# A change to a kernel

A Trainium2 kernel in raw Bass for eight cores. Each change is traced through the code before it is run; then its result is given, and at the end why.

## The inputs

From the reference program:

~~~python
D_MODEL = 1024
BATCH = 16
SEQ = 2048
DEPTH = 1
CHUNK = 64
CONV_CH = D_MODEL
CONV_WIDTH = 31
RET_HEADS = 4
RET_DK = D_MODEL // RET_HEADS
RET_DV = 2 * RET_DK
RET_QK = RET_HEADS * RET_DK
RET_V = RET_HEADS * RET_DV
FFN_HIDDEN = 2816
FFN_CONV_WIDTH = 3
PLE_DIM = 256
ROPE_BASE = 10000.0
LN_EPS = 1e-5
DEEPNORM_ALPHA = (2.0 * DEPTH) ** 0.25
DEEPNORM_BETA = (8.0 * DEPTH) ** -0.25
SPLIT_IDX = (
    CONV_CH,
    2 * CONV_CH,
    2 * CONV_CH + RET_QK,
    2 * CONV_CH + 2 * RET_QK,
    2 * CONV_CH + 2 * RET_QK + RET_V,
    2 * CONV_CH + 2 * RET_QK + 2 * RET_V,
    2 * CONV_CH + 2 * RET_QK + 2 * RET_V + D_MODEL,
)
IN_COLS = 2 * CONV_CH + 2 * RET_QK + 2 * RET_V + 2 * D_MODEL
def setup_inputs(seed: int = 0) -> dict:
    key = jax.random.key(seed)
    ks = jax.random.split(key, 32)
    f32 = jnp.float32
    L = DEPTH
    x = jax.random.normal(ks[0], (BATCH, SEQ, D_MODEL), f32)
    offsets = jax.random.randint(ks[1], (BATCH, 1), 0, 64) * CHUNK
    positions = (offsets + jnp.arange(SEQ, dtype=jnp.int32)[None, :]).astype(jnp.int32)
    p = jax.random.normal(ks[2], (DEPTH, BATCH, SEQ, PLE_DIM), f32)
    beta = DEEPNORM_BETA
    def gain(k, shape):
        return 1.0 + 0.05 * jax.random.normal(k, shape, f32)
    def small(k, shape):
        return 0.02 * jax.random.normal(k, shape, f32)
    return {
        'x': x,
        'positions': positions,
        'p': p,
        'ln0_g': gain(ks[3], (D_MODEL,)),
        'ln0_b': small(ks[4], (D_MODEL,)),
        'w_in': jax.random.normal(ks[5], (L, D_MODEL, IN_COLS), f32) * D_MODEL ** -0.5,
        'b_gate': small(ks[6], (L, 2, D_MODEL)),
        'conv_dw_w': jax.random.normal(ks[7], (L, CONV_WIDTH, CONV_CH), f32) * CONV_WIDTH ** -0.5,
        'conv_dw_b': small(ks[8], (L, CONV_CH)),
        'conv_ln_g': gain(ks[9], (L, CONV_CH)),
        'conv_ln_b': small(ks[10], (L, CONV_CH)),
        'w_conv_o': _xavier(ks[11], (L, CONV_CH, D_MODEL), beta),
        'b_conv_o': small(ks[12], (L, D_MODEL)),
        'ret_gn_g': gain(ks[13], (L, RET_HEADS, RET_DV)),
        'w_ret_o': _xavier(ks[14], (L, RET_V, D_MODEL), beta),
        'w_out': _xavier(ks[15], (L, D_MODEL, D_MODEL), beta),
        'ln1_g': gain(ks[16], (L, D_MODEL)),
        'ln1_b': small(ks[17], (L, D_MODEL)),
        'w_ffn_up': _xavier(ks[18], (L, D_MODEL, 2 * FFN_HIDDEN), beta),
        'ffn_dw_w': jax.random.normal(ks[19], (L, FFN_CONV_WIDTH, 2 * FFN_HIDDEN), f32) * FFN_CONV_WIDTH ** -0.5,
        'ffn_dw_b': small(ks[20], (L, 2 * FFN_HIDDEN)),
        'w_ffn_down': _xavier(ks[21], (L, FFN_HIDDEN, D_MODEL), beta),
        'w_ple': _xavier(ks[22], (L, PLE_DIM, D_MODEL), beta),
        'w_ple_gate': jax.random.normal(ks[23], (L, D_MODEL, D_MODEL), f32) * D_MODEL ** -0.5,
        'b_ple_gate': small(ks[24], (L, D_MODEL)),
        'ln2_g': gain(ks[25], (L, D_MODEL)),
        'ln2_b': small(ks[26], (L, D_MODEL)),
    }
~~~

## The kernel

This version passes the check below. Parts that the changes do not touch are left out, as marked.

~~~python
import contextlib
import numpy as np
import concourse.bass as bass
import concourse.mybir as mybir
from concourse.bass_utils import run_bass_kernel_spmd
F32 = mybir.dt.float32
BF16 = mybir.dt.bfloat16
I32 = mybir.dt.int32
AF = mybir.ActivationFunctionType
ALU = mybir.AluOpType
NCORES = 8
D = 1024
SEQ = 2048
TB = 512
NBLK = 8
TOK = 4096
H = 4
# ... lines 18 to 20 left out
NSLOT = 6
# ... lines 22 to 40 left out
NW = len(WALL)
# ... lines 42 to 46 left out
    for i, key in enumerate(WALL):
# ... lines 48 to 116 left out
    P = np.zeros((128, NP), np.float32)
# ... lines 118 to 140 left out
class Ring:
# ... lines 142 to 147 left out
    def take(self, key):
        assert key not in self.at, key
        self.at[key] = (self.count % self.n, self.count // self.n)
        self.count += 1
    def slot(self, key):
# ... lines 153 to 156 left out
    def freed(self, key):
        s, turn = self.at[key]
        return self.frees[s], turn + 1
# ... lines 160 to 164 left out
    def full_sem(self, key):
        return self.fulls[self.at[key][0]]
    def free_sem(self, key):
        return self.frees[self.at[key][0]]
def build_nc(nblk=NBLK):
# ... lines 170 to 179 left out
    wb_d = nc.dram_tensor("weights_bf", [NW, 128, 2048], BF16).ap()
# ... lines 181 to 184 left out
    with contextlib.ExitStack() as st:
# ... lines 186 to 189 left out
        def sem(name):
            return st.enter_context(nc.semaphore(name))
# ... lines 192 to 196 left out
        ONB = sb("ONB", [128, 128], BF16)
# ... lines 198 to 200 left out
        SF = sb("SF", [128, H, 2, 512], F32)
        WR = sb("WR", [128, NSLOT, 2048], BF16)
        BB = sb("BB", [128, 8, TB], BF16)
        XFS = sb("XFS", [128, 10240], BF16)
        UM = sb("UM", [128, 8 * 544], BF16)
        UH = sb("UH", [128, 8, 30], BF16)
        CS = sb("CS", [128, 2, TB], F32)
        RET = sb("RET", [128, 23296], BF16)
        Y32 = sb("Y32", [128, 8, TB], F32)
        FR = sb("FR", [128, 8, TB], F32)
# ... lines 211 to 222 left out
        U = UM[:].rearrange("p (f t) -> p f t", f=8)
# ... lines 224 to 237 left out
        A2 = FR[:].rearrange("p (s a) t -> p s a t", s=4)
        FRB = FR[:].rearrange("p a t -> p (a t)").bitcast(BF16)
        TH = T[:].rearrange("p t c -> p (t c)").bitcast(BF16)
        YBS = [FRB[:, 0:4096].rearrange("p (f t) -> p f t", f=8), TH[:, 0:4096].rearrange("p (f t) -> p f t", f=8)]
# ... lines 242 to 254 stand in the diff
        assert len(STAGE) == NW
# ... lines 256 to 261 stand in the diff
        COS = CS[:, 0, :]
        SIN = CS[:, 1, :]
        def pc(name, f=None, n=1):
            o, w = PCOLS[name]
            if f is None:
                return PAR[:, o:o + w]
            return PAR[:, o + f:o + f + n]
        def lnc(kind, tt, c, n=1):
            o = 128 + kind * 64 + tt * 16 + c
# ... lines 271 to 274 left out
        P = Ring(nc, st, "ps", 8)
        def bank(key):
            return PS[P.slot(key)]
        def bankb(key):
            return PS[P.slot(key)][:].bitcast(BF16)
        c_par, c_mk, c_id = sem("par_here"), sem("mask_here"), sem("ident_here")
        ones_made, cw_made, cw_kept = sem("ones_made"), sem("conv_weights_made"), sem("conv_weights_kept")
        negh_made, id4_made = sem("negh_made"), sem("id4_made")
        st_here = {r: sem("stage_here_" + r) for r in REGION}
        act_cast, dve_cast = sem("act_cast"), sem("dve_cast")
        w_kept = [sem("w_kept%d" % i) for i in range(NSLOT)]
        w_full = [sem("w_full%d" % i) for i in range(NSLOT)]
        dn_used = sem("dn_used")
        x0_here = [sem("x0_here%d" % i) for i in range(4)]
        x_here = [sem("x_here%d" % i) for i in range(4)]
        h_gone = [sem("h_gone%d" % i) for i in range(4)]
        r_here = [sem("res_here%d" % i) for i in range(4)]
        o_gone = [sem("o_gone%d" % i) for i in range(4)]
        pos_here, p_here = sem("pos_here"), sem("p_here")
        gv_here, bv_here = sem("gv_here"), sem("bv_here")
        l_var = [sem("ln%d_var" % i) for i in range(3)]
        l_rs = [sem("ln%d_rstd" % i) for i in range(3)]
        l_norm = [sem("ln%d_norm" % i) for i in range(3)]
        h_made, xb_made, xb1_made, h1_made, o_made = sem("h_made"), sem("xb_made"), sem("xb1_made"), sem("h1_made"), sem("o_made")
        b1_mul = sem("ln1_scaled")
        e_made, e_gone = sem("end_made"), sem("end_gone")
        r_arg, r_cs = sem("rope_arg"), sem("rope_cs")
# ... lines 302 to 310 stand in the diff
        f_corr, f_acc, f_conv, f_silu, f_hid = sem("ffn_halo"), sem("ffn_acc"), sem("ffn_conv"), sem("ffn_silu"), sem("ffn_hid")
        g_tanh, t_add = sem("pgate_tanh"), sem("ple_add")
        v_step, p_step = sem("dve_step"), sem("pool_step")
# ... lines 314 to 317 left out
        def nonfirst(b):
            return sum(1 for i in range(b) if not first(i))
        GSEQ, BSEQ = [("g0", 0)], [("b0", 0)]
        for b in range(nblk):
            if b > 0 and b + 1 < nblk:
# ... lines 323 to 334 left out
        wslot = []
        wturn = []
        wprev = []
        staged = []
# ... lines 339 to 344 left out
        def stage_user(i):
            return max((k for k in range(i) if STAGE[k] == STAGE[i]), default=None)
        def by_dve(k):
            return JOBS[k][0] == 0 and WALL[JOBS[k][1]][0] == "uv"
        def cast_done(k):
            n = sum(1 for j in range(k + 1) if by_dve(j) == by_dve(k))
            return (dve_cast if by_dve(k) else act_cast), n
        def written_back(k):
            return JOBS[k][0] == 1 or JOBS[k][1] not in LATER
# ... lines 354 to 360 left out
        def _(pe):
            def take(key):
                P.take(key)
                if P.turn(key):
                    pe.wait_ge(*P.before(key))
                return PS[P.slot(key)]
# ... lines 367 to 388 left out
            def pair(b, name, i, X, keys):
                W = chunk(b, (name, i), 8, keys[1])
                for q in range(2):
                    bk = take(keys[q])
                    mm8(bk[:], W, slice(q * 128, (q + 1) * 128), X).then_inc(P.full_sem(keys[q]), 1)
            def xt(b):
                for tt in range(4):
# ... lines 396 to 401 left out
                    ins.then_inc(P.full_sem(key), 1)
            def h1t(b, tt):
# ... lines 404 to 409 left out
                ins.then_inc(P.full_sem(key), 1)
            def conv_first(b):
                for tt in range(4):
                    pe.wait_ge(*P.freed(("xt", b, tt)))
# ... lines 414 to 428 left out
            def conv(b):
                for f in range(8):
                    key = ("dw", b, f)
# ... lines 432 to 434 left out
                    elif f % 2 == 0:
                        W = chunk(b, ("cw", f // 2), 64, ("dw", b, f + 1))
                    if f % 4 == 0:
                        if b == 0:
                            pe.wait_ge(ur0_here[f // 4], 256)
                        else:
                            pe.wait_ge(ur_here[f // 4], 256 * b)
                    bk = take(key)
                    for kq in range(8):
                        for g in range(4):
                            ins = pe.matmul(bk[32 * g:32 * g + 32, :], lhsT=W[:, (f % 2) * 32 + g * 8 + kq, :],
# ... lines 446 to 452 stand in the diff
                    bk = take(key)
                    for f in range(8):
                        ins = pe.matmul(bk[:], lhsT=ONB[:], rhs=X[:, f, :], start=f == 0, stop=f == 7)
                    ins.then_inc(P.full_sem(key), 1)
# ... lines 457 to 459 left out
            def head_vg(b, h, part):
                W = [chunk(b, ("vg"[part], h, kq), 4, ("vg", b, h, part, 3)) for kq in range(2)]
                for tt in range(4):
# ... lines 463 to 465 left out
                    bk = take(key)
                    for kt in range(8):
                        ins = pe.matmul(bk[:], lhsT=BB[:, kt, tt * 128:(tt + 1) * 128], rhs=W[kt // 4][:, kt % 4, :],
                                        start=kt == 0, stop=kt == 7)
                    ins.then_inc(P.full_sem(key), 1)
            def scores(b, h):
# ... lines 472 to 479 left out
                ins.then_inc(P.full_sem(key), 1)
                for c in range(2):
                    key = ("sc", b, h, c)
                    bk = take(key)
# ... lines 484 to 488 left out
                    ins.then_inc(P.full_sem(key), 1)
            def sums(b, h, c):
                n = 4 * b + h
                if c == 0:
                    pe.wait_ge(*P.freed(("kt", b, h)))
                    pe.wait_ge(*P.freed(("vg", b, h, 0, 3)))
                for d in range(0 if c == 1 and last(b) else 2):
                    key = ("pk", b, h, c, d)
                    bk = take(key)
# ... lines 498 to 500 left out
                    ins.then_inc(P.full_sem(key), 1)
                pe.wait_ge(*P.freed(("sc", b, h, c)))
# ... lines 503 to 505 left out
                elif inter:
                    pe.wait_ge(sb0_made, 2 * (4 * nonfirst(b) + h) + 2)
                for it in range(2):
                    tt = 2 * c + it
                    key = ("y", b, h, tt)
                    bk = take(key)
# ... lines 512 to 532 left out
            def gate_co(b, mp):
                Wg = chunk(b, ("ga", mp), 8, ("ga", b, 2 * mp + 1))
                Wc = chunk(b, ("co", mp), 8, ("co", b, 2 * mp + 1))
                for q in range(2):
                    m = 2 * mp + q
                    cols = slice(q * 128, (q + 1) * 128)
                    bk = take(("ga", b, m))
# ... lines 540 to 542 left out
                    bk = take(("co", b, m))
# ... lines 544 to 550 left out
            for b in range(nblk):
# ... lines 552 to 581 left out
                for m in range(8):
                    key = ("ro", b, m)
                    W = chunk(b, ("ro", m), 16, key)
                    bk = take(key)
                    for kt in range(16):
                        ins = pe.matmul(bk[:], lhsT=W[:, kt, :], rhs=RTT[:, kt, :], start=kt == 0, stop=kt == 15)
                    ins.then_inc(P.full_sem(key), 1)
# ... lines 589 to 591 left out
                for tt in range(4):
                    for half in range(2):
# ... lines 594 to 599 left out
                        bk = take(key)
# ... lines 601 to 603 left out
                        ins.then_inc(P.full_sem(key), 1)
# ... lines 605 to 609 left out
                for tt in range(4):
                    pe.wait_ge(*P.freed(("h1t", b, tt)))
                for jp in range(11):
                    Wu = [chunk(b, (("ug", "uv")[part], jp), 8, ("up", b, jp * 2 + 1, part)) for part in range(2)]
                    for q in range(2):
                        for part in range(2):
                            key = ("up", b, jp * 2 + q, part)
                            bk = take(key)
                            mm8(bk[:], Wu[part], slice(q * 128, (q + 1) * 128), BA).then_inc(P.full_sem(key), 1)
# ... lines 619 to 627 left out
                ins.then_inc(P.full_sem(key), 1)
                Wp = chunk(b, ("ple",), 2, ("pp", b, 1, 3))
                for half in range(2):
                    W = [chunk(b, ("pg", half, kq), 4, ("pg", b, half, 3)) for kq in range(2)]
                    for tt in range(4):
                        tok = slice(tt * 128, (tt + 1) * 128)
                        key = ("pg", b, half, tt)
                        bk = take(key)
                        for kt in range(8):
                            ins = pe.matmul(bk[:], lhsT=BA[:, kt, tok], rhs=W[kt // 4][:, kt % 4, :], start=kt == 0, stop=kt == 7)
                        ins.then_inc(P.full_sem(key), 1)
                        if half == 0 and tt == 0:
                            pe.wait_ge(*P.freed(("pt", b)))
                        key = ("pp", b, half, tt)
                        bk = take(key)
# ... lines 643 to 650 stand in the diff
                        W = {}
                        for tt in range(4):
                            for c in range(6):
                                if tt == 0:
                                    W[c] = chunk(b, ("dn", half, c), 4, keys[3])
                                    pe.wait_ge(f_hid, NJ * (b + 1))
                                if c == 0:
                                    bk = take(keys[tt])
                                for k in range(4 if c < 5 else 2):
                                    j = 4 * c + k
                                    ins = pe.matmul(bk[:], lhsT=HID[:, j, tt * 128:(tt + 1) * 128], rhs=W[c][:, k, :], start=j == 0, stop=j == NJ - 1)
                            ins.then_inc(P.full_sem(keys[tt]), 1)
                        break
                    for c in range(6):
# ... lines 665 to 667 left out
                        if c == 0:
                            bks = [take(k) for k in keys]
                        pe.wait_ge(f_hid, NJ * b + 4 * c + nj)
                        for tt in range(4):
# ... lines 672 to 674 left out
                            if c == 5:
                                ins.then_inc(P.full_sem(keys[tt]), 1)
# ... lines 677 to 682 left out
        def slot_free(eng, n):
            p = wprev[n]
            if p is None:
                return
            last = wlast[p]
            if last[0] is dn_used:
# ... lines 689 to 691 left out
            if p in staged and written_back(staged.index(p)):
                eng.wait_ge(*kept(staged.index(p)))
        @block.scalar
        def _(act):
            def cast(b, i):
                if (b, i) not in JOBS:
                    return
                k = JOBS.index((b, i))
                assert not by_dve(k)
# ... lines 701 to 706 stand in the diff
                               scale=lnc(kind, tt, 14)).then_inc(l_norm[kind], 1)
            def xt_out(b, tt):
                key = ("xt", b, tt)
# ... lines 710 to 717 left out
            def conv_gate(b, f):
                key = ("cg", b, f)
                act.wait_ge(*P.full(key))
                if f >= 4:
                    act.wait_ge(*P.freed(("cv", b, f - 4)))
# ... lines 723 to 725 left out
            def conv_out(b, f):
# ... lines 727 to 730 left out
                act.activation(out=Y32[:, f, :], in_=bank(key)[:], func=AF.Identity, bias=pc("cdb", f)).then_inc(c_y, 1)
# ... lines 732 to 734 left out
                act.activation(out=SQS[b == 0][:, f, :], in_=bank(key)[:], func=AF.Square, bias=pc("cdb", f)).then_inc(P.free_sem(key), 1)
# ... lines 736 to 740 left out
            def conv_silu(b):
                act.preload_act_table_set("sqrt_and_others")
                act.wait_ge(*P.freed(("e", b)))
                act.activation(out=ST[:, 1, :], in_=ST[:, 1, :], func=AF.Sqrt, bias=pc("eps", 0)).then_inc(ln_sd, 1)
                act.preload_act_table_set("silu_and_others")
                for f in range(8):
                    act.wait_ge(c_norm, 8 * b + f + 1)
                    act.activation(out=BA[:, f, :], in_=Y32[:, f, :], func=AF.Silu, bias=pc("clb", f), scale=pc("clg", f)).then_inc(c_silu, 1)
# ... lines 749 to 754 left out
            def state_start(b, h):
# ... lines 756 to 761 left out
                for d in range(2):
                    act.wait_ge(*P.freed(("pk", b - 1, h, 1, d)))
                    act.activation(out=SBF[:, 0, d, :], in_=SF[:, h, d, :], func=AF.Copy).then_inc(sb0_made, 1)
# ... lines 765 to 833 left out
            for b in range(nblk):
# ... lines 835 to 915 left out
                if not first(b):
                    act.wait_ge(f_corr, nonfirst(b) + 1)
# ... lines 918 to 940 left out
                if b == 0:
                    act.wait_ge(*cast_done(79))
                if b + 1 < nblk:
# ... lines 944 to 949 left out
                act.activation(out=PT[:], in_=bankb(key).rearrange("p (k t) -> p k t", k=2), func=AF.Copy).then_inc(P.free_sem(key), 1)
                cast(b, 81)
                cast(b, 82)
# ... lines 953 to 959 stand in the diff
                    if i == 7:
                        for k in range(84, 89):
                            cast(b, k)
                if b + 1 < nblk:
# ... lines 964 to 966 left out
        def _(dve):
            done = [0]
            def step(ins):
                ins.then_inc(v_step, 1)
                done[0] += 1
            def settle():
                dve.wait_ge(v_step, done[0])
            def tt2(out, in0, in1, op):
                return dve.tensor_tensor(out=out, in0=in0, in1=in1, op=op)
            def stt(out, in0, scalar, in1, op0, op1):
                return dve.scalar_tensor_tensor(out=out, in0=in0, scalar=scalar, in1=in1, op0=op0, op1=op1)
            def stats(kind, b, tt):
# ... lines 979 to 981 left out
                dve.bn_aggr(out=lnc(kind, tt, 12, 2), in_=lnc(kind, tt, 0, 12)).then_inc(l_var[kind], 1)
# ... lines 983 to 988 left out
            def x0_gain(tt):
                dve.wait_ge(*gv_at("g0", 0))
                dve.wait_ge(l_var[0], tt + 1)
                step(stt(T[:, tt, :], T[:, tt, :], lnc(0, tt, 12), GV[:], ALU.subtract, ALU.mult))
            def x0_cast(tt):
                settle()
                dve.wait_ge(*bv_at("b0", 0))
                dve.wait_ge(l_rs[0], tt + 1)
                stt(XB[:, tt, :], T[:, tt, :], lnc(0, tt, 14), BV[:], ALU.mult, ALU.add).then_inc(xb_made, 1)
            def x_cast(b, tt):
                dve.wait_ge(*h_at(b, tt))
                dve.tensor_copy(out=XB[:, tt, :], in_=T[:, tt, :]).then_inc(xb_made, 1)
            def u_halo(b):
                dve.memset(U[:, :, 542:544], 0.0)
# ... lines 1003 to 1009 stand in the diff
                dve.wait_ge(*P.full(key))
                dve.wait_ge(*P.freed(("cg", b, f)))
                stt(U[:, f, 30:542], FC[:, f % 4, :], 1.0, bank(key)[:], ALU.add, ALU.mult).then_inc(P.free_sem(key), 1)
# ... lines 1013 to 1019 stand in the diff
                slot_free(dve, staged[i])
                dve.tensor_copy(out=WR[:, wslot[staged[i]], :], in_=stage_of(i)).then_inc(dve_cast, 1)
            def conv_yb(b, f):
                if b == 0 and f == 0:
                    for tt in range(4):
                        dve.wait_ge(h_gone[tt], 16)
                dve.wait_ge(c_y, 8 * b + f + 1)
                dve.tensor_copy(out=YBS[b == 0][:, f, :], in_=Y32[:, f, :]).then_inc(yb_made, 1)
            def conv_var(b):
                ke, km = ("e", b), ("m", b)
                dve.wait_ge(*P.full(ke))
                dve.wait_ge(*P.freed(km))
                tt2(ST[:, 1, :], bank(ke)[:], ST[:, 1, :], ALU.subtract).then_inc(P.free_sem(ke), 1)
            def conv_norm(b):
                for f in range(8):
                    step(tt2(Y32[:, f, :], Y32[:, f, :], ST[:, 0, :], ALU.subtract))
# ... lines 1036 to 1039 left out
                for f in range(8):
                    tt2(Y32[:, f, :], Y32[:, f, :], ST[:, 1, :], ALU.mult).then_inc(c_norm, 1)
            def rope_arg(b):
# ... lines 1043 to 1052 left out
                for which in range(2):
# ... lines 1054 to 1069 left out
                    stt(src, cs, float(2 * np.pi), src, ALU.mult, ALU.add).then_inc(r_arg, 1)
# ... lines 1071 to 1188 left out
            for b in range(nblk):
# ... lines 1190 to 1230 left out
                for m in range(8):
# ... lines 1232 to 1238 left out
                    stt(FC[:, 2 + m % 2, :], FR[:, m, :], 1.0, bank(key)[:], ALU.add, ALU.mult).then_inc(P.free_sem(key), 1)
                    dve.wait_ge(*P.freed(key))
                    tt2(MIX[:, m, :], FC[:, 2 + m % 2, :], Y32[:, m, :], ALU.add).then_inc(mix_made, 1)
# ... lines 1242 to 1274 left out
                else:
# ... lines 1276 to 1278 left out
                    settle()
                    step(tt2(CORR[:, :, :, 0], CORR[:, :, :, 0], CORR[:, :, :, 1], ALU.add))
                    settle()
                    tt2(CORR[:, :, :, 1], ZV[:, :, :, 1], FW[:, :, :, 0], ALU.mult).then_inc(f_corr, 1)
                    dve.wait_ge(f_corr, nonfirst(b) + 1)
                for j in range(NJ):
# ... lines 1285 to 1288 left out
                    for part in range(2):
                        dve.wait_ge(f_acc, 44 * b + 2 * j + part + 1)
                        step(stt(A[:, part, 1:512], bank(keys[part])[:, 0:511], w1[part], A[:, part, 1:512], ALU.mult, ALU.add))
                    for part in range(2):
                        settle()
                        stt(A[:, part, 2:512], bank(keys[part])[:, 0:510], w0[part], A[:, part, 2:512], ALU.mult, ALU.add).then_inc(P.free_sem(keys[part]), 1)
                    dve.wait_ge(*P.freed(keys[0]))
                    dve.wait_ge(*P.freed(keys[1]))
# ... lines 1297 to 1305 stand in the diff
                    dve.wait_ge(*P.full(key))
                    if i == 0:
                        dve.wait_ge(*gv_at("bpg", b))
                    if i >= 4:
                        dve.wait_ge(t_add, 8 * b + i - 3)
                    tt2(FC[:, i % 4, :], bank(key)[:], GV[:, half * 512:half * 512 + 512], ALU.add).then_inc(P.free_sem(key), 1)
                def ple(i):
# ... lines 1313 to 1317 left out
                    stt(FC[:, i % 4, :], FC[:, i % 4, :], 1.0, bank(key)[:], ALU.add, ALU.mult).then_inc(P.free_sem(key), 1)
                    dve.wait_ge(*P.freed(key))
                    dve.wait_ge(h1_made, 4 * b + tt + 1)
                    stt(T[:, tt, hs], FC[:, i % 4, :], float(0.5 / ALPHA), T[:, tt, hs], ALU.mult, ALU.add).then_inc(t_add, 1)
                for i in range(8):
# ... lines 1323 to 1329 stand in the diff
                    conv_norm(b + 1)
                    rope_arg(b + 1)
                dn_out(b, 0)
                if b + 1 < nblk:
                    dn_out(b, 1)
            b = nblk - 1
            for tt in range(4):
                dve.wait_ge(*P.freed(("dn", b, 0, tt)))
                step(dve.bn_stats(out=lnc(2, tt, 0, 6), in_=T[:, tt, 0:512]))
            dve.wait_ge(*gv_at("g2", b))
            dve.wait_ge(*bv_at("b2", b))
            for tt in range(4):
# ... lines 1342 to 1344 left out
                stt(T[:, tt, 512:1024], bank(key)[:], float(1.0 / ALPHA), T[:, tt, 512:1024], ALU.mult, ALU.add).then_inc(P.free_sem(key), 1)
                dve.wait_ge(*P.freed(key))
                step(dve.bn_stats(out=lnc(2, tt, 6, 6), in_=T[:, tt, 512:1024]))
# ... lines 1348 to 1353 left out
                for half in range(2):
                    hs = slice(half * 512, half * 512 + 512)
                    stt(T[:, tt, hs], T[:, tt, hs], lnc(2, tt, 14), BV[:, hs], ALU.mult, ALU.add).then_inc(e_made, 1)
        @block.gpsimd
        def _(pool):
            done = [0]
            def step(ins):
                ins.then_inc(p_step, 1)
                done[0] += 1
            def settle():
                pool.wait_ge(p_step, done[0])
            def tt2(out, in0, in1, op):
                return pool.tensor_tensor(out=out, in0=in0, in1=in1, op=op)
            def rstd(kind, b, tt):
                pool.wait_ge(l_var[kind], 4 * b + tt + 1)
# ... lines 1369 to 1374 left out
                pool.tensor_scalar(out=lnc(kind, tt, 15), in0=lnc(kind, tt, 12), scalar1=-1.0, scalar2=r, op0=ALU.mult,
                                   op1=ALU.mult).then_inc(l_rs[kind], 1)
            def y_rstd(b, h, c):
                n = 4 * b + h
                pool.wait_ge(y_var, 4 * n + 2 * c + 2)
                if n >= 2:
                    m = n - 2
                    pool.wait_ge(*P.freed(("y", m // 4, m % 4, 2 * c + 1)))
# ... lines 1383 to 1392 left out
            def rotated(b, h, which):
# ... lines 1394 to 1396 left out
                tt2(dst[:, 0, :], FC[:, 0, :], FC[:, 1, :], ALU.subtract).then_inc(qk_made, 1)
                pool.wait_ge(*P.freed(("qk", b, h, which, 0)))
                tt2(dst[:, 1, :], FC[:, 2, :], FC[:, 3, :], ALU.add).then_inc(qk_made, 1)
# ... lines 1400 to 1405 left out
            def rows(b, tt):
                r0 = b * TB + tt * 128
                return slice(r0, r0 + 128)
            def h_make(b, tt):
# ... lines 1410 to 1414 left out
                tt2(T[:, tt, :], T[:, tt, :], BV[:], ALU.add).then_inc(h_made, 1)
# ... lines 1416 to 1419 left out
            def out_make(b, tt):
# ... lines 1421 to 1423 left out
                step(tt2(T[:, tt, :], T[:, tt, :], GV[:], ALU.mult))
                settle()
                tt2(T[:, tt, :], T[:, tt, :], BV[:], ALU.add).then_inc(o_made, 1)
# ... lines 1427 to 1430 left out
            def x_load(b, tt):
                if b == 1:
                    pool.wait_ge(h_gone[tt], 16)
                    pool.wait_ge(xb_made, tt + 1)
                    pool.wait_ge(*cast_done(19 + tt // 2))
                else:
                    pool.wait_ge(o_gone[tt], 16 * (b - 1))
                pool.dma_start(out=T[:, tt, :], in_=x_d[rows(b, tt), :]).then_inc(x_here[tt], 16)
            def ga_plus(b, m):
# ... lines 1440 to 1445 stand in the diff
            pool.dma_start(out=IDB[:], in_=id_d).then_inc(c_id, 16)
            pool.memset(NEGH[:], -0.5).then_inc(negh_made, 1)
            load_g("g0")
# ... lines 1449 to 1454 left out
            for q in range(4):
                n = slice(64 * q, 64 * q + 64)
                tt2(CWB[:, n, :], ID4[:].unsqueeze(1).broadcast_to([128, 64, 32]),
                    pc("cdw", 64 * q, 64).unsqueeze(2).broadcast_to([128, 64, 32]), ALU.mult).then_inc(cw_made, 1)
            for tt in range(4):
                pool.wait_ge(xb_made, tt + 1)
                step(pool.tensor_scalar(out=T[:, tt, :], in0=T[:, tt, :], scalar1=lnc(0, tt, 14), scalar2=1.0, op0=ALU.mult, op1=ALU.mult))
                settle()
                tt2(T[:, tt, :], T[:, tt, :], BV[:], ALU.add).then_inc(h_made, 1)
                h_store(0, tt)
            pool.wait_ge(halo_u, 1)
            pool.wait_ge(*cast_done(6))
            for k in range(32):
                if k % 16 == 0:
                    pool.wait_ge(*P.freed(("cv", 0, 3 + 4 * (k // 16))))
                half, g, tap = k // 16, k // 4 % 4, k % 4
                pool.dma_start(out=UR[half][32 * tap:32 * tap + 32, :, g, :],
                               in_=U[32 * g:32 * g + 32, 4 * half:4 * half + 4, tap:tap + 540]).then_inc(ur0_here[half], 16)
            for b in range(nblk):
                nxt = b + 1 < nblk
# ... lines 1475 to 1525 left out
                if nxt:
# ... lines 1527 to 1537 left out
                load_g("bpg")
                load_b("b2")
                pool.wait_ge(c_norm, 8 * (b + 1))
                pool.dma_start(out=PL, in_=p_d[b * TB:(b + 1) * TB, :].rearrange("(t p) c -> p t c", p=128)).then_inc(p_here, 16)
# ... lines 1542 to 1547 stand in the diff
                rstd(2, nblk - 1, tt)
            for tt in range(4):
                pool.wait_ge(o_gone[tt], 16 * (nblk - 1))
        @block.sync
        def _(sp):
            def shift_copy(b, i):
                if i == 0:
                    sp.wait_ge(halo_u, b + 1)
                    if b == 1:
                        sp.wait_ge(*cast_done(57))
                        sp.wait_ge(*cast_done(56))
                    sp.wait_ge(*P.full(("h1t", b - 1, 3)))
                if i % 16 == 0:
                    sp.wait_ge(*P.freed(("cv", b, 3 + 4 * (i // 16))))
                half, g, tap = i // 16, i // 4 % 4, i % 4
                sp.dma_start(out=UR[half][32 * tap:32 * tap + 32, :, g, :],
                             in_=U[32 * g:32 * g + 32, 4 * half:4 * half + 4, tap:tap + 540]).then_inc(ur_here[half], 16)
            def stage_load(k):
                again, i = JOBS[k]
# ... lines 1567 to 1573 stand in the diff
                    sp.wait_ge(*P.full(("e", 0)))
                if k == NW:
                    sp.wait_ge(*P.full(("e", 1)))
                    sp.wait_ge(c_silu, 16)
                if k in (22, 23):
                    sp.wait_ge(c_silu, 8)
                if k == 36:
                    sp.wait_ge(*P.full(("dw", 0, 7)))
                if k in (46, 47) or (again and 44 <= i < 56):
                    sp.wait_ge(*P.freed(("rt", again, 3, 1)))
                if k in (58, 59):
                    sp.wait_ge(mix_made, 8)
                if again and 79 <= i < 80:
                    sp.wait_ge(*P.freed(("wo", 1, 3, 1)))
                if k == 80 or (again and i > 80):
                    for half in range(2):
                        sp.wait_ge(ur_here[half], 256 * (again + 1))
# ... lines 1591 to 1602 stand in the diff
                    if b + 1 < nblk:
                        sp.wait_ge(h_gone[tt], 16 * (b + 2))
                        sp.wait_ge(xb_made, 4 * (b + 1) + tt + 1)
                    else:
                        sp.wait_ge(o_gone[tt], 16 * b)
                    r0 = b * TB + tt * 128
                    sp.dma_start(out=T[:, tt, :], in_=hs_d[r0:r0 + 128, :]).then_inc(r_here[tt], 16)
# ... lines 1610 to 1615 left out
                sp.dma_start(out=T[:, tt, :], in_=x_d[tt * 128:(tt + 1) * 128, :]).then_inc(x0_here[tt], 16)
            for tt in range(4):
                sp.wait_ge(x0_here[tt], 16)
            for i in range(7):
# ... lines 1620 to 1628 stand in the diff
                if wturn[n] is not None and name not in seen:
                    seen.add(name)
                    first_read.add((b, name))
            for n, (b, name) in enumerate(wq):
                s = wslot[n]
                if name == ("ro", 3):
                    residual(b)
                if name[0] in ("ug", "uv") and name[1] >= 3 and b + 1 < nblk:
# ... lines 1637 to 1639 left out
                if name == ("ple",) and b + 1 < nblk:
                    pos_load(b + 1)
                if wturn[n] is None:
                    i = staged.index(n)
# ... lines 1644 to 1654 stand in the diff
                        sp.dma_start(out=cw_d.rearrange("n p c -> p n c"), in_=FRB.rearrange("p (n c) -> p n c", n=4)).then_inc(cw_kept, 16)
                    continue
                if n < staged[NW - 1]:
                    ahead = sum(1 for k in staged if k < n) + (2 if name[0] in ("cg", "cv") else 1)
# ... lines 1659 to 1667 stand in the diff
                else:
                    i = WIDX[name]
                    src = wb_d[i]
# ... lines 1671 to 1673 left out
                sp.dma_start(out=WR[:, s, 0:sz], in_=src[:, 0:sz]).then_inc(w_full[s], 16)
            for tt in range(4):
                for half in range(2):
                    r0 = (nblk - 1) * TB + tt * 128
                    hs = slice(half * 512, half * 512 + 512)
                    sp.wait_ge(e_made, 2 * tt + half + 1)
                    sp.dma_start(out=out_d[r0:r0 + 128, hs], in_=T[:, tt, hs]).then_inc(e_gone, 16)
# ... lines 1681 to 1685 left out
    P, mk = _pack_params(inp)
# ... lines 1687 to 1714 left out
~~~

## The check

Each version is built for the chip and then run in the instruction-level simulator with its race detector on. The run must end, and the outputs must be finite and agree with the reference within bounds. A version can fail by a data race, a semaphore race, a deadlock, NaN or inf, wrong values, a read of memory that it has not written, or a refusal by the build. The simulator fills memory that was never written with NaN and refuses most reads of bytes that still belong to an earlier tile.

## Change 1, to the kernel above

~~~diff
--- before.py
+++ after.py
@@ -242,13 +242,14 @@
         SQS = [FRB[:, 4096:8192].rearrange("p (f t) -> p f t", f=8), TH[:, 4096:8192].rearrange("p (f t) -> p f t", f=8)]
         REGION = {
             "t0": T[:, 0:2, :].rearrange("p t c -> p (t c)"), "t1": T[:, 2:4, :].rearrange("p t c -> p (t c)"),
+            "s2": SF[:, 0:2, :, :].rearrange("p h d e -> p (h d e)"),
             "s": SF[:, 2:4, :, :].rearrange("p h d e -> p (h d e)"),
             "r0": RET[:, 0:4096].bitcast(F32), "r1": RET[:, 4096:8192].bitcast(F32),
             "ra": RET[:, 11264:15360].bitcast(F32), "rb": RET[:, 15360:19456].bitcast(F32),
             "f0": FR[:, 0:4, :].rearrange("p a t -> p (a t)"), "f1": FR[:, 4:8, :].rearrange("p a t -> p (a t)"),
             "y0": Y32[:, 0:4, :].rearrange("p a t -> p (a t)"), "y1": Y32[:, 4:8, :].rearrange("p a t -> p (a t)"),
             "u": UM[:, 0:4096].bitcast(F32), "x": XFS[:, 0:4096].bitcast(F32)}
-        STAGE = ("s y0 y1 r0 r1 ra rb s y0 y1 r0 r1 s y0 f0 f1 r0 r1 s t0 t1 r1 y0 y1 f0 f1 s r1 y0 y1 f0 f1 "
+        STAGE = ("s y0 y1 r0 r1 ra rb s y0 y1 r0 r1 s y0 s2 u r0 r1 s t0 t1 r1 y0 y1 f0 f1 s r1 y0 y1 f0 f1 "
                  "y0 y1 f0 f1 u f0 f1 u f0 f1 u f0 f1 u ra rb u ra rb ra rb ra rb ra "
                  "rb ra y0 y1 y0 y1 y0 y1 y0 y1 y0 y1 y0 y1 y0 y1 y0 y1 y0 y1 y0 y1 "
                  "y0 y1 u ra rb x u ra rb x u ra rb x u ra rb").split()
@@ -256,6 +257,8 @@
         LATER = []
         JOBS = [(0, i) for i in range(NW)]
         assert len(STAGE) == len(JOBS)
+        YS, QS = FR[:, 0, :], FR[:, 1, :]
+        YSB, QSB = FRB[:, 2048:2560], FRB[:, 2560:3072]
         CWB = FRB.rearrange("p (n c) -> p n c", c=32)
         PL = ST[:, 0, :].bitcast(BF16).rearrange("p (t c) -> p t c", t=4)
         ZH = ZHT[:, :].rearrange("p (c t) -> p c t", c=44)
@@ -302,9 +305,11 @@
         rot_m, qk_made = sem("rot_mul"), sem("qk_made")
         sb0_made, sb1_made = sem("state_start_bf"), sem("state_mid_bf")
         y_var, y_rs, rb_made = sem("y_var"), sem("y_rstd"), sem("rb_made")
+        u_kept = sem("conv_halo_kept")
         cg_made, halo_u = sem("cg_tanh"), sem("halo_u")
         ur0_here = [sem("ur0_here%d" % i) for i in range(2)]
         ur_here = [sem("ur_here%d" % i) for i in range(2)]
+        ys_made, qs_made = sem("conv_y_sum"), sem("conv_square_sum")
         c_y, yb_made = sem("conv_y"), sem("conv_yb")
         ln_sd, ln_rs, c_norm, c_silu = sem("cln_sd"), sem("cln_rs"), sem("conv_norm"), sem("conv_silu")
         ta_made, tp_made, tb_made, mix_made = sem("ga_tanh"), sem("ga_plus"), sem("gb_tanh"), sem("mix_made")
@@ -446,7 +451,15 @@
                                             rhs=UR[f // 4][:, f % 4, g, 4 * kq:4 * kq + 512], start=kq == 0, stop=kq == 7)
                     ins.then_inc(P.full_sem(key), 1)
             def conv_stats(b):
-                pe.wait_ge(yb_made, 8 * (b + 1))
+                if b > 0:
+                    pe.wait_ge(ys_made, b)
+                    pe.wait_ge(qs_made, b)
+                    for kind, X in (("m", YSB), ("e", QSB)):
+                        key = (kind, b)
+                        bk = take(key)
+                        pe.matmul(bk[:], lhsT=ONB[:], rhs=X, start=True, stop=True).then_inc(P.full_sem(key), 1)
+                    return
+                pe.wait_ge(yb_made, 8)
                 pe.wait_ge(*P.freed(("dw", b, 7)))
                 for kind, X in (("m", YBS[b == 0]), ("e", SQS[b == 0])):
                     key = (kind, b)
@@ -643,8 +656,8 @@
                         for k in range(2):
                             ins = pe.matmul(bk[:], lhsT=PT[:, k, tok], rhs=Wp[:, k, half * 512:(half + 1) * 512], start=k == 0, stop=k == 1)
                         ins.then_inc(P.full_sem(key), 1)
-                    if half == 0 and b + 1 < nblk:
-                        conv_stats(b + 1)
+                        if half == 1 and tt == 1 and b + 1 < nblk:
+                            conv_stats(b + 1)
                 for half in range(2):
                     keys = [("dn", b, half, tt) for tt in range(4)]
                     if half == 1 and b == nblk - 1:
@@ -701,6 +714,15 @@
                 act.wait_ge(*stage_full(k))
                 slot_free(act, staged[k])
                 act.activation(out=WR[:, wslot[staged[k]], :], in_=stage_of(k), func=AF.Copy).then_inc(act_cast, 1)
+                if k > 0 and by_dve(k - 1):
+                    write_back(k - 1)
+                write_back(k)
+            def write_back(k):
+                if not written_back(k):
+                    return
+                slot = wslot[staged[k]]
+                act.wait_ge(*cast_done(k))
+                act.dma_start(out=wb_d[JOBS[k][1]], in_=WR[:, slot, :]).then_inc(w_kept[slot], 16)
             def normalise(kind, b, tt):
                 act.wait_ge(l_rs[kind], 4 * b + tt + 1)
                 act.activation(out=T[:, tt, :], in_=T[:, tt, :], func=AF.Identity, bias=lnc(kind, tt, 15),
@@ -953,7 +975,7 @@
                 for i in range(8):
                     act.wait_ge(*P.freed(("pg", b, i // 4, i % 4)))
                     act.activation(out=FC[:, i % 4, :], in_=FC[:, i % 4, :], func=AF.Tanh, scale=0.5).then_inc(g_tanh, 1)
-                    if i == 3 and b + 1 < nblk:
+                    if i == 5 and b + 1 < nblk:
                         conv_mean(b + 1)
                     if i == 3:
                         cast(b, 83)
@@ -1003,7 +1025,7 @@
                 if first(b):
                     dve.memset(U[:, :, 0:30], 0.0).then_inc(halo_u, 1)
                 else:
-                    settle()
+                    dve.wait_ge(u_kept, nonfirst(b) + 1)
                     dve.tensor_copy(out=U[:, :, 0:30], in_=UH[:]).then_inc(halo_u, 1)
             def conv_val(b, f):
                 key = ("cv", b, f)
@@ -1013,7 +1035,7 @@
             def u_keep(b):
                 if b + 1 < nblk and not first(b + 1):
                     dve.wait_ge(*P.freed(("cv", b, 7)))
-                    step(dve.tensor_copy(out=UH[:], in_=U[:, :, 512:542]))
+                    dve.tensor_copy(out=UH[:], in_=U[:, :, 512:542]).then_inc(u_kept, 1)
             def cast(i):
                 assert by_dve(i)
                 dve.wait_ge(*stage_full(i))
@@ -1297,9 +1319,6 @@
                     tt2(A[:, :, 0:2], A[:, :, 0:2], CORR[:, :, j, :], ALU.add).then_inc(f_conv, 1)
                     if b == 0 and j % 2 == 1 and j < 16:
                         cast(62 + j)
-                if b + 1 < nblk:
-                    for f in range(8):
-                        conv_yb(b + 1, f)
                 def bias(i):
                     half, tt = i // 4, i % 4
                     key = ("pg", b, half, tt)
@@ -1323,7 +1342,7 @@
                     bias(i)
                     if i >= 1:
                         ple(i - 1)
-                    if i == 4 and b + 1 < nblk:
+                    if i == 6 and b + 1 < nblk:
                         conv_var(b + 1)
                 ple(7)
                 if b + 1 < nblk:
@@ -1440,6 +1459,27 @@
                 pool.wait_ge(*P.freed(("ga", b, m)))
                 pool.tensor_scalar(out=FC[:, m % 4, :], in0=FC[:, m % 4, :], scalar1=1.0, scalar2=1.0, op0=ALU.add,
                                    op1=ALU.mult).then_inc(tp_made, 1)
+            def conv_sums(b):
+                pool.wait_ge(c_y, 8 * b + 2)
+                step(tt2(YS, Y32[:, 0, :], Y32[:, 1, :], ALU.add))
+                pool.wait_ge(*P.freed(("dw", b, 0)))
+                pool.wait_ge(*P.freed(("dw", b, 1)))
+                step(tt2(QS, SQS[0][:, 0, :], SQS[0][:, 1, :], ALU.add))
+                for f in range(2, 8):
+                    pool.wait_ge(c_y, 8 * b + f + 1)
+                    pool.wait_ge(p_step, done[0] - 1)
+                    ins = tt2(YSB if f == 7 else YS, YS, Y32[:, f, :], ALU.add)
+                    if f == 7:
+                        ins.then_inc(ys_made, 1)
+                    else:
+                        step(ins)
+                    pool.wait_ge(*P.freed(("dw", b, f)))
+                    pool.wait_ge(p_step, done[0] - (f < 7))
+                    ins = tt2(QSB if f == 7 else QS, QS, SQS[0][:, f, :], ALU.add)
+                    if f == 7:
+                        ins.then_inc(qs_made, 1)
+                    else:
+                        step(ins)
             def h1_add(b, tt):
                 pool.wait_ge(xb1_made, 4 * b + tt + 1)
                 tt2(T[:, tt, :], T[:, tt, :], BV[:], ALU.add).then_inc(h1_made, 1)
@@ -1542,6 +1582,8 @@
                 for j in range(NJ):
                     pool.wait_ge(f_silu, NJ * b + j + 1)
                     tt2(HID[:, j, :], A2[:, j % 4, 0, :], A2[:, j % 4, 1, :], ALU.mult).then_inc(f_hid, 1)
+                if nxt:
+                    conv_sums(b + 1)
                 pool.wait_ge(*P.freed(("pg", b, 1, 3)))
                 load_g("g2")
             for tt in range(4):
@@ -1567,7 +1609,11 @@
                 p = stage_user(k)
                 if p is not None:
                     sp.wait_ge(*cast_done(p))
-                if k in (14, 15):
+                if k == 15:
+                    sp.wait_ge(u_kept, 1)
+                    for half in range(2):
+                        sp.wait_ge(ur0_here[half], 256)
+                if k in (24, 25):
                     sp.wait_ge(cw_kept, 16)
                     sp.wait_ge(*P.full(("dw", 0, 7)))
                 if k in (19, 20):
@@ -1591,12 +1637,6 @@
                 if k in (81, 82, 83) or (again and i > 80):
                     sp.wait_ge(*P.full(("dw", again + 1, 7)))
                 sp.dma_start(out=stage_of(k), in_=wf_d[i]).then_inc(st_here[STAGE[k]], 16)
-            def write_back(k):
-                if not written_back(k):
-                    return
-                s = wslot[staged[k]]
-                sp.wait_ge(*cast_done(k))
-                sp.dma_start(out=wb_d[JOBS[k][1]], in_=WR[:, s, :]).then_inc(w_kept[s], 16)
             def residual(b):
                 for tt in range(4):
                     sp.wait_ge(h_gone[tt], 16 * (b + 1))
@@ -1620,9 +1660,7 @@
                 stage_load(i)
             pos_load(0)
             sp.dma_start(out=MK[:].rearrange("p h i -> p (h i)"), in_=mk_d).then_inc(c_mk, 16)
-            back = 0
             loaded = 7
-            cast_seen = -1
             seen = set()
             first_read = set()
             for n, (b, name) in enumerate(wq):
@@ -1644,11 +1682,6 @@
                     if i >= loaded:
                         stage_load(i)
                         loaded = i + 1
-                    p = stage_user(i)
-                    cast_seen = max(cast_seen, i - 6, -1 if p is None else p)
-                    while back <= cast_seen:
-                        write_back(back)
-                        back += 1
                     if i == 9:
                         for q in range(4):
                             sp.wait_ge(cw_made, q + 1)
@@ -1659,9 +1692,6 @@
                     while loaded < ahead:
                         stage_load(loaded)
                         loaded += 1
-                while back < len(JOBS) and staged[back] < n:
-                    write_back(back)
-                    back += 1
                 slot_free(sp, n)
                 if name[0] == "cw":
                     src = cw_d[name[1]]
~~~

### Trace

1. The diff, hunk by hunk.
   - REGION gains "s2" (SF heads 0 and 1). STAGE jobs 14 and 15 move from f0/f1 to s2/u.
   - YS, QS (FR rows 0, 1) and YSB, QSB (halves of FR row 2) are named.
   - Semaphores u_kept, ys_made and qs_made are new.
   - PE `conv_stats` for b > 0 becomes two single matmuls, and moves to half 1, tt 1.
   - `write_back` moves from the SP queue to the ACT queue.
   - `conv_mean` moves to i == 5 and `conv_var` to i == 6.
   - `u_halo`/`u_keep` use u_kept instead of v_step.
   - DVE loses `conv_yb(b + 1, f)`; Pool gains `conv_sums`.
   - `stage_load` gets new waits at k = 15 and at 24, 25.
   - SP loses its `back` loops.

2. STAGE counting. The rows hold 32, 24, 22 and 17 entries, 95 in all. Jobs 14 = s2, 15 = u, 24 = f0, 25 = f1, 36 = u, 77 and 79 = y1, 80 = u. The first FR job is now 24. FR holds CWB until `cw_kept` and `("dw", 0, 7)`; the wait that guarded 14 and 15 now stands at 24 and 25. Closed.

3. Job 15 writes UM[:, 0:4096]. Who still needs U of block 0? The 32 Pool copies read it, 16 per half, so `ur0_here[half]` ends at 256; `u_keep(0)` reads it too. The new code waits for `u_kept` 1 and both 256s. Job 36 then finds `stage_user` 15 and waits for its cast. Could SP hang there? The old code waited at 14 for `("dw", 0, 7)`, which itself needs all the ur0 copies. The new part is u_keep(0), which needs only `("cv", 0, 7)` freed; its place in the DVE queue is left out, but its printed input depends on jobs 0 to 7, already loaded. No printed line closes a cycle.

4. Job 14 writes SF heads 0, 1. Does the state of head 0 land there before cast 14 has read it? The DVE state lines and the place of cast 14 are left out. By size, the weights are 8 cg/cv and then 6 per head, so 14 opens head 1 as 26 opens head 3, and 26 is the last "s" job over heads 2, 3. The relation of 14 to head 0 is that of 26 to head 2. An ACT cast queued before the `vg` evacuations precedes the `pk` sums, since PE waits for freed `("vg", b, h, 0, 3)`. The unseen position leaves a residual risk.

5. SP is no longer held at 14 by dw(0,7), so jobs 16 to 18 load earlier. 16 (r0) waits for cast 10, 17 (r1) for cast 11, 18 (s) for cast 12, through `stage_user`. 19, 20 keep `("e", 0)` and 22, 23 keep c_silu 8. Each region has its own wait.

6. write_back on ACT. For k by ACT, `act.wait_ge(*cast_done(k))` puts completion before the DMA, which increments `w_kept[slot]` by 16. `slot_free` waits for kept before the slot is recast, so one slot never has two DMAs in flight on its semaphore. DVE casts 63, 65, ..., 77 are followed by ACT casts 64, ..., 78, each of which writes back k − 1. The last job, 94, is not "uv", so nothing is missed. The Trainium skill's DMA page lets ACT issue a plain DMA through the hardware generator.

7. Could ACT hang waiting for a DVE cast? Cast 78 waits for DVE cast 77, made after the A2 work of j = 15, which needs ACT's f_acc of j = 15. A cast of 78 queued before that would hang, but its call is left out. The slot of 78 is the one of the chunk six earlier, so 78 sits naturally late. Casts 64 to 76 interleaved in the same loop look back only to a DVE cast of an earlier j. No cycle shows.

8. Lost SP waits: did anything lean on the removed `cast_done`? Load 80 overwrites U that u_keep(1) reads. Load 79 has `stage_user` 77 and so still waits for the DVE cast at j = 15. Reading wb_d back needs kept; that wait is in the left-out 1671–1673, and the semaphore still follows the DMA. Names `back` and `cast_seen` have no printed use left.

9. u_kept counts. first(b) holds at b = 0 and, with 2048/512, at 4. u_keep increments for b = 0, 1, 2, 4, 5, 6. u_halo(1) waits for 1, u_halo(3) for 3, u_halo(5) for nonfirst(5) + 1 = 4, which is u_keep(4). Exact.

10. conv_sums, with done = D. YS 0+1 gives D+1, QS 0+1 gives D+2. At f = 2 the wait is D+1, YS becomes D+3; the next wait is D+2, QS becomes D+4. At f = 6 YS is D+11 and QS D+12. At f = 7 the first wait is D+11, and the second, with (f < 7) false, is D+12. Each RAW on YS and QS is covered. Every square waits for `P.freed(("dw", b, f))`, which ACT's Square increments; every Y32 row waits for c_y.

11. Overlaps. Rows 0, 1 are A2 slot 0 and row 2 is in slot 1; SQS[0] is rows 4 to 7. The last A2 readers of slots 0 and 1 are Pool's own j = 20, 21, earlier in its queue and on the same partitions. The GPSIMD page of the Trainium skill warns only of partitions that a different core wrote, and here each core meets its own; the order itself comes with `c_y`, since ACT waits for `f_hid` of j = 21 before it adds to `c_y`. All operands are SBUF, legal for GpSimd.

12. Does conv_norm overwrite Y32 while Pool reads it? conv_norm follows conv_var, which waits for full `e`, whose matmul waits for qs_made, the last Pool sum. FR's later ACT writers follow conv_silu, which waits for freed `e`.

13. Ring at the moved conv_stats, with pg(0,0) at n: pp(1,1) is n+11, m n+12, e n+13, pg(1,2) n+14. m takes the bank of pg(0,2), freed by bias(2); e that of pp(0,2), freed by ple(2). ACT reaches conv_mean after tanh 5, needing only bias(5). DVE reaches bias(6) after PE passes e, then conv_var. PE waits for Pool, Pool for c_y; the old DVE order already required c_y before any bias, so ACT gives it earlier. The dn banks n+20, n+21 wait for m and e, freed by ACT and DVE without dn. No cycle.

14. Values. One matmul over the sum of eight rows equals eight accumulated matmuls. The sums are kept in float32 and rounded once to bf16; mean and square carry errors averaged over 128 partitions. Both matmuls have start and stop set, so neither inherits old bits.

15. Forecast: the printed lines leave no fault. The riskiest new access is Pool's writing of FR rows 0 to 2 and reading of Y32 beside DVE, closed by f_silu before it and by the qs_made to `e` chain after it. Remaining doubt is over the left-out places of cast 14 and cast 78.

Verdict before the run: it passes the check (chance of passing: 77 in 100).

### Result

The version passed the check. It also gave the right result on a Trainium2 chip.

## Why change 1 passed

A near version failed with a data race:

~~~text
RaceCondition: Single-core race (core 0)
WRITE(UM) without proper synchronization with prior op READ(UM) which is DVE instruction #37, but this WRITE is only synchronized with DVE instructions through #36. The current op is SDMA packets on HWDGE queue of SP (qSPDynamicHW) engines 0,1,2,3,4,5,6,7,8,9,10,11,12,13,14,15 (#23 on engine 0).
Prior Instruction I-24836 : DVE TensorCopy out=[dt.bfloat16@UH_set:[[240, 128], [1, 240]]] in=[dt.bfloat16@UM_set+512:[[4352, 128], [544, 8], [1, 30]]]  update:S[dve_step]++1
[cut]
~~~

From that version to this one:

~~~diff
--- before.py
+++ after.py
@@ -306,4 +306,5 @@
         sb0_made, sb1_made = sem("state_start_bf"), sem("state_mid_bf")
         y_var, y_rs, rb_made = sem("y_var"), sem("y_rstd"), sem("rb_made")
+        u_kept = sem("conv_halo_kept")
         cg_made, halo_u = sem("cg_tanh"), sem("halo_u")
         ur0_here = [sem("ur0_here%d" % i) for i in range(2)]
@@ -1025,5 +1026,5 @@
                     dve.memset(U[:, :, 0:30], 0.0).then_inc(halo_u, 1)
                 else:
-                    settle()
+                    dve.wait_ge(u_kept, nonfirst(b) + 1)
                     dve.tensor_copy(out=U[:, :, 0:30], in_=UH[:]).then_inc(halo_u, 1)
             def conv_val(b, f):
@@ -1035,5 +1036,5 @@
                 if b + 1 < nblk and not first(b + 1):
                     dve.wait_ge(*P.freed(("cv", b, 7)))
-                    step(dve.tensor_copy(out=UH[:], in_=U[:, :, 512:542]))
+                    dve.tensor_copy(out=UH[:], in_=U[:, :, 512:542]).then_inc(u_kept, 1)
             def cast(i):
                 assert by_dve(i)
@@ -1610,4 +1611,5 @@
                     sp.wait_ge(*cast_done(p))
                 if k == 15:
+                    sp.wait_ge(u_kept, 1)
                     for half in range(2):
                         sp.wait_ge(ur0_here[half], 256)
~~~

The riskiest place is job 15. `STAGE` now sends it to "u", and its load writes `UM[:, 0:4096]` while block 0's conv input still lies there.

Two kinds of reader remain. The 32 Pool copies into `UR` are covered by `sp.wait_ge(ur0_here[half], 256)`. `u_keep(0)`, a DVE copy of `U[:, :, 512:542]` into `UH`, is covered only by `sp.wait_ge(u_kept, 1)`.

The near version lacked that line. Its message names exactly this pair: a DVE TensorCopy into `UH` from UM+512, eight runs of 30 with step 544, against an SP DMA write to UM, ordered with DVE only "through #36" where the read is #37. With rows of 544, the 30-column runs of f = 0 to 6 end by column 3806, inside the load; the run of f = 7 starts at 4320, outside it.

Rule, from the message: a write must be ordered after each earlier reader itself, and a wait reaching the instruction before it is not enough. In the old kernel "u" was first loaded at job 36, after SP's `c_silu` 8 wait for jobs 22 and 23. DVE's `conv_norm` feeds that count, so it likely covered the copy; the place of `u_keep` is left out.

The counts of `u_kept` also fit: `u_halo(5)` waits for 4, which `u_keep(4)` supplies.

The trace in hindsight. The forecast was right. Step 3 decided it: it named both readers of U, including `u_keep(0)`, and the line that closes each; step 9 recounted `u_kept` correctly.

Step 6 is incomplete: "DVE casts 63, 65, ..., 77" are eight, while the printed loop over 11 `jp` gives eleven "uv" weights; the other three are cast at left-out places, and its "nothing is missed" rests partly on them.

Step 4's order of head weights and step 7's "six earlier" slot rested on left-out lines. The pass settles, for the simulator, the doubts over casts 14 and 78; the chip run also finished with right values.

To carry over. When a staging load is moved onto a buffer earlier in the run, list every reader of the old contents on every engine, small keep copies included, and check that the loading queue waits for each reader's own completion rather than for the work before it.
